# A change to a kernel

A Trainium2 kernel in raw Bass. Each change is traced through the code before it is run; then its result is given, and at the end why.

## The inputs

From the reference program:

~~~python
D_MODEL = 1024
BATCH = 1
SEQ = 256
DEPTH = 2
DEC_BATCH = 8
DEC_SEQ = 8
PAST_LEN = 2048
PAGE_SIZE = 128
A_HEADS = 8
A_HEAD = 64
A_WIDTH = A_HEADS * A_HEAD
LORA_W = 64
LORA_A = 64
LORA_G = 160
SHIFT_W = 3 * A_WIDTH + LORA_W + LORA_A + LORA_G
A_SPLITS = [A_WIDTH, 2 * A_WIDTH, 3 * A_WIDTH, 3 * A_WIDTH + LORA_W, 3 * A_WIDTH + LORA_W + LORA_A]
GN_EPS_A = 64e-5
B_HEADS = 8
B_DK = 64
B_DV = 128
B_QK = B_HEADS * B_DK
B_V = B_HEADS * B_DV
RET_W = 2 * B_QK + 2 * B_V
RET_CHUNK = 128
ROPE_BASE = 10000.0
GN_EPS_B = 1e-5
IN_W = SHIFT_W + RET_W + 2 * D_MODEL
D_FF = -(-8 * D_MODEL // (3 * 256)) * 256
RMS_EPS = 1e-6
kernel_name = 'hybrid_rwkv7_retention_decoder'
_drawn_inputs = setup_inputs
def setup_inputs(seed: int = 0) -> dict:
    key = jax.random.key(seed)
    ks = jax.random.split(key, 32)
    f32 = jnp.float32
    nrm = lambda k, shape, s: jax.random.normal(k, shape, f32) * s
    gain = lambda k, shape: 1.0 + 0.05 * jax.random.normal(k, shape, f32)
    return {
        'x_prompt': nrm(ks[0], (BATCH, SEQ, D_MODEL), 1.0),
        'x_sample': nrm(ks[1], (DEC_BATCH, DEC_SEQ, D_MODEL), 1.0),
        'state_wkv': nrm(ks[2], (DEPTH, DEC_BATCH, A_HEADS, A_HEAD, A_HEAD), 0.1),
        'state_ret': nrm(ks[3], (DEPTH, DEC_BATCH, B_HEADS, B_DK, B_DV), 0.1),
        'state_shift': nrm(ks[4], (DEPTH, DEC_BATCH, SHIFT_W), 1.0),
        'norm_mix_pre': gain(ks[5], (DEPTH, D_MODEL)),
        'w_in': nrm(ks[6], (DEPTH, D_MODEL, IN_W), D_MODEL ** -0.5),
        'mu_shift': jax.random.uniform(ks[7], (DEPTH, SHIFT_W), f32),
        'w0': jax.random.uniform(ks[8], (DEPTH, A_WIDTH), f32, -6.0, 0.0),
        'lora_w_up': nrm(ks[9], (DEPTH, LORA_W, A_WIDTH), 0.5 * LORA_W ** -0.5),
        'a0': nrm(ks[10], (DEPTH, A_WIDTH), 0.3),
        'lora_a_up': nrm(ks[11], (DEPTH, LORA_A, A_WIDTH), 0.5 * LORA_A ** -0.5),
        'lora_g_up': nrm(ks[12], (DEPTH, LORA_G, A_WIDTH), LORA_G ** -0.5),
        'k_k': 0.85 + 0.02 * jax.random.normal(ks[13], (DEPTH, A_WIDTH), f32),
        'k_a': gain(ks[14], (DEPTH, A_WIDTH)),
        'r_k': nrm(ks[15], (DEPTH, A_HEADS, A_HEAD), 0.1),
        'gn_a_gain': gain(ks[16], (DEPTH, A_WIDTH)),
        'gn_a_bias': nrm(ks[17], (DEPTH, A_WIDTH), 0.02),
        'w_out_a': nrm(ks[18], (DEPTH, A_WIDTH, D_MODEL), A_WIDTH ** -0.5),
        'gn_b_gain': gain(ks[19], (DEPTH, B_V)),
        'gn_b_bias': nrm(ks[20], (DEPTH, B_V), 0.02),
        'w_out_b': nrm(ks[21], (DEPTH, B_V, D_MODEL), B_V ** -0.5),
        'w_o': nrm(ks[22], (DEPTH, D_MODEL, D_MODEL), D_MODEL ** -0.5),
        'norm_mix_post': gain(ks[23], (DEPTH, D_MODEL)),
        'norm_ffn_pre': gain(ks[24], (DEPTH, D_MODEL)),
        'w_ffn_gate': nrm(ks[25], (DEPTH, D_MODEL, D_FF), D_MODEL ** -0.5),
        'w_ffn_up': nrm(ks[26], (DEPTH, D_MODEL, D_FF), D_MODEL ** -0.5),
        'w_ffn_down': nrm(ks[27], (DEPTH, D_FF, D_MODEL), D_FF ** -0.5),
        'norm_ffn_post': gain(ks[28], (DEPTH, D_MODEL)),
    }
def setup_inputs(seed=0):
    import zlib
    import numpy as np
    out = dict(_drawn_inputs(seed))
    spreads = {}
    factors = {'gn_a_bias': 3.285, 'gn_b_bias': 2.971}
    for name, (base, spread) in spreads.items():
        noise = np.random.default_rng([zlib.crc32(name.encode()), seed]).standard_normal(out[name].shape)
        drawn = base * np.exp(spread * noise) if base else spread * noise
        out[name] = __import__('jax').numpy.asarray(drawn.astype(out[name].dtype))
    for name, factor in factors.items():
        out[name] = (out[name] * factor).astype(out[name].dtype)
    return out
~~~

## The kernel

This version passes the check below. Parts that the changes do not touch are left out, as marked.

~~~python
import numpy as np
import concourse.bass as bass
from concourse import mybir
from concourse.alu_op_type import AluOpType as ALU
from contextlib import ExitStack
DEPTH, D, KT = 2, 1024, 8
TP, NSEQ, SEQ_S = 256, 8, 8
TS = NSEQ * SEQ_S
T = TP + TS
HP, C = 4, 64
NST = HP + 1
NCHUNK = TP // C
# ... lines 13 to 18 left out
T_ZA, T_QK, T_V, T_GATE, T_GAB = 0, 15, 23, 31, 39
# ... lines 20 to 30 left out
X_GROUP_OF = [i for i, (a, b) in enumerate(X_GROUPS) for _ in range(a, b)]
# ... lines 32 to 35 left out
for _n, _w in (("mix_pre", 8), ("mix_post", 8), ("ffn_pre", 8), ("ffn_post", 8), ("mu", ZA), ("w0", 4), ("a0", 4),
               ("k_k", 4), ("k_a", 4), ("r_k", 4), ("gna_g", 4), ("gna_b", 4), ("gnb_g", 8), ("gnb_b", 8)):
# ... lines 38 to 56 left out
PIECE_AT = {at: (n // 3, THIRDS[n % 3]) for n, at in enumerate((2, 5, 8, 12, 16, 20, 24, 28, 32, 37, 42, 48))}
# ... lines 58 to 70 left out
JOB_AT = {j: i + 1 for i, j in enumerate(JOBS)}
# ... lines 72 to 75 left out
V_AT, A_AT, P_AT = ({op: i + 1 for i, op in enumerate(ops)} for ops in (V_OPS, A_OPS, P_OPS))
SEQ = [("w", 0), ("u", 0), ("ys", 0), ("w", 1), ("u", 1), ("as0", SAMPLE), ("ys", 1), ("w", 2), ("as1", SAMPLE), ("u", 2),
       ("as2", SAMPLE), ("ys", 2), ("as3", SAMPLE), ("w", 3), ("w", SAMPLE), ("u", 3), ("u", SAMPLE), ("ys", 3), ("y", SAMPLE),
       ("s0", SAMPLE), ("s1", SAMPLE), ("s2", SAMPLE), ("s3", SAMPLE)]
# ... lines 80 to 84 left out
TAIL = [("gate", 0), ("s", 0), ("mean", 0), ("mean", 1), ("s", 1), ("gate", 1), ("s", 2), ("mean", 2), ("mean", 3), ("gate", 2),
        ("var", 0), ("var", 1), ("s", 3), ("var", 2), ("var", 3)]
BONUS_AFTER = [("as0", SAMPLE), ("as1", SAMPLE), ("as2", SAMPLE), ("as3", SAMPLE)]
TAIL_USES = [n for n in TAIL if n[0] not in ("s", "gate")]
SEQ_AT = {n: i + 1 for i, n in enumerate(SEQ)}
EVAC = [q for n in SEQ if n[0] not in ("as0", "as1", "as2") for q in ([("state", n[1]), n] if n[0] == "ys" else [n])]
EVAC_AT = {n: i + 1 for i, n in enumerate(EVAC)}
# ... lines 92 to 94 left out
OPS_AT = {n: i + 1 for i, n in enumerate(OPS)}
# ... lines 96 to 99 left out
BESIDE = {("u", 0): [("y'", 0), ("s'", 0)], ("as0", SAMPLE): [("w'", SAMPLE)], ("as1", SAMPLE): [("y'", SAMPLE)]}
for _c in range(1, NCHUNK):
    BESIDE |= {("ys", _c - 1): [("w'", _c)], ("w", _c): [("s'", _c)], ("u", _c): [("y'", _c)]}
# ... lines 103 to 109 stand in the diff
    ACT = mybir.ActivationFunctionType
    AX = mybir.AxisListType
    ctx = ExitStack()
    with ctx:
        def sb(name, cols, dt=F32):
            return ctx.enter_context(nc.sbuf_tensor(name, [128, cols], dt))
# ... lines 116 to 118 left out
        def at(name, kb, cols, dt=F32):
            assert kb * KB + cols * 4 <= 126 * KB
            return nc.alloc_sbuf_tensor_at(name, [128, cols], dt, offset=int(arena_base + kb * KB))
# ... lines 122 to 125 left out
        h_hi, h_lo = sb("h_hi", 8 * T + 64, F32R), sb("h_lo", 8 * T + 64, F32R)
# ... lines 127 to 136 left out
        sig, cs, p_in, p_prev, p_inv, a_gate, kk, tmp4 = (at(n, 5 * i, 4 * T) for i, n in enumerate(
            ("sig", "cs", "p_in", "p_prev", "p_inv", "a_gate", "kk", "tmp4")))
        xt, makt, e_sq, m_sq = (at(n, 5 * i, 1280) for i, n in enumerate(("xt", "makt", "e_sq", "m_sq")))
# ... lines 140 to 148 left out
        g_a, bonus = at("g_a", 99, 1280), at("bonus", 104, 1280)
# ... lines 150 to 158 left out
        w_v, s_v, w_vs = (at(n, kb, 256) for n, kb in (("w_v", 94), ("s_v", 95), ("w_vs", 96)))
        v_exp, u_exp = [at("v_exp0", 20, 256), at("v_exp1", 21, 256)], [at("u_exp0", 22, 256), at("u_exp1", 23, 256)]
        y_a, sq_a = at("y_a", 70, 1280), at("sq_a", 75, 1280)
# ... lines 162 to 170 left out
        v_sum, cross_sum = [at("v_sum0", 49.5, 5), at("v_sum1", 49.625, 5)], at("cross_sum", 49.75, 1)
        kdk, kexp = at("kdk", 90, 256), at("kexp", 91, 256)
# ... lines 173 to 179 stand in the diff
        tmp1 = at("tmp1", 106, T)
# ... lines 181 to 186 stand in the diff
        opened = dense + core[3:5]
        banks = core + [dense[2], dense[0], dense[1]]
# ... lines 189 to 200 left out
        def many(n, *names, unit=1):
            return [Signal(name, n, unit) for name in names]
# ... lines 203 to 212 left out
        dve_step, = many(DVE_STEPS, "dve_step")
        pool_step, = many(POOL_STEPS, "pool_step")
# ... lines 215 to 234 left out
        bonus_in, bonus_out, ya_ready = many(HP, "bonus_in", "bonus_out", "ya_ready")
        ret_upd_evac, = many(2 * HP, "ret_upd_evac")
        lora_done, lora_evac = many(12, "lora_done", "lora_evac")
# ... lines 238 to 244 stand in the diff
        round_v, = many(len(V_OPS), "round_v")
        round_a, = many(len(A_OPS), "round_a")
# ... lines 247 to 252 left out
        act_step, = many(ACT_STEPS, "act_step")
        seq_ops, = many(len(OPS), "seq_ops")
        rotated, = many(8, "rotated")
# ... lines 256 to 259 left out
        var_b, yb_high, yb_ready, m_ready = many(8, "var_b", "yb_high", "yb_ready", "m_ready")
        v_summed, v_centred, squared_b, root_b, yb_done = many(HP, "v_summed", "v_centred", "squared_b", "root_b", "yb_done")
# ... lines 262 to 291 left out
        def ch(t, c, lo=0, hi=T):
            return t[:, c * T + lo:c * T + hi]
# ... lines 294 to 318 left out
        ident, blk, pick, ones = (fx[:, o:o + 128] for o in (F_ID, F_BLK, F_PICK, F_ONES))
        i2 = fx[:, F_I2:F_I2 + C]
        def vec_of(layer):
            def vec(name, c, n=1):
                o = layer * NPV + PV[name][0] + c
                return pv[:, o:o + n]
# ... lines 325 to 343 left out
        def _(sp):
# ... lines 345 to 348 left out
            for i in range(4):
                cols = slice(2 * i * T, (2 * i + 2) * T)
                sp.dma_start(x[:, cols], x_t[:, cols]).then_inc(x_loaded[i], 16)
# ... lines 352 to 364 left out
            for i, (lo, hi) in enumerate(X_GROUPS):
# ... lines 366 to 369 left out
        def _(pool):
            def plus_one(t, s):
                return pool.tensor_tensor(pairs(t, s, C), pairs(t, s, C), bc(i2, 1, 4), ALU.add)
            def by_seq(t):
                return t.rearrange("p m (s t) -> p m s t", s=NSEQ)
            pool.memset(h_hi[:, 8 * T:].bitcast(F32), 0.0).then_inc(pad_ready, 1)
            pool.memset(h_lo[:, 8 * T:].bitcast(F32), 0.0).then_inc(pad_ready, 1)
            pool.wait_ge(fixed_loaded, 16)
            for layer in range(DEPTH):
# ... lines 379 to 403 left out
                steps = [0]
                def link(ins):
                    steps[0] += 1
                    ins.then_inc(pool_step.sem, 1)
                def rotate(i):
                    if i in (0, HP):
                        both = cos_sin[:, :].rearrange("p (a t) -> p a t", a=2)
                        link(pool.tensor_tensor(both, both, bc(root[:, :], 1, 2), ALU.mult))
                        pool.wait_ge(*pool_step(layer, steps[0]))
                    link(pool.tensor_tensor(ch(qk_rot, i), ch(qk_rot, i), cos_sin[:, T:2 * T], ALU.mult))
                    link(pool.tensor_tensor(rot_tmp[:, :], ch(qk_raw, i), cos_sin[:, 0:T], ALU.mult))
                    pool.wait_ge(*pool_step(layer, steps[0]))
                    pool.tensor_tensor(ch(qk_rot, i), ch(qk_rot, i), rot_tmp[:, :], ALU.add).then_inc(rotated.sem, 1)
                    pool.wait_ge(*rotated(layer, i + 1))
# ... lines 418 to 423 left out
                for h in range(HP):
                    s3 = s0_st[:, h * 512:(h + 1) * 512].rearrange("p (s c) -> p s c", s=NSEQ)
# ... lines 426 to 437 stand in the diff
                        pool.wait_ge(*seq_done(layer, SEQ_AT["s3", SAMPLE]))
                    elif hp >= 2:
                        pool.wait_ge(*mixed(layer, hp - 1))
                    sums = v_sum[hp % 2]
                    pool.tensor_tensor(v_cent[hp % 2][:, 0:512].rearrange("p (b h d) -> p b h d", b=2, h=2), v_pair(hp),
# ... lines 443 to 454 stand in the diff
            act.dma_start(pv[:, :].rearrange("p (d n) -> p d n", d=DEPTH), pvec.rearrange("d p n -> p d n")).then_inc(vec_loaded, 16)
            act.dma_start(fx[:, :], fixed).then_inc(fixed_loaded, 16)
# ... lines 457 to 467 left out
            def high_all(upto):
                while made[0] <= min(upto, DEPTH * NT - 1):
# ... lines 470 to 473 left out
                    act.activation(w_hi[n % RING][:, :], w_raw[n % RING][:, :], ACT.Copy).then_inc(hi_ready.sem, 1)
                    made[0] += 1
            def open_x(layer, k, gain, ready):
                for c in range(KT):
                    ready(c)
                    act.activation(ch(h_hi, c), ch(x, c), ACT.Copy, scale=vec_of(layer)(gain, c)).then_inc(h_high.sem, 1)
                    act.activation(ch(sq8, c), ch(x, c), ACT.Square).then_inc(x_squared.sem, 1)
# ... lines 481 to 490 left out
            for layer in range(DEPTH):
                vec = vec_of(layer)
                def high(upto, base=layer * NT):
                    high_all(base + upto)
                steps = [0]
                def inverse_root(dst, src, scale, bias=0.0):
                    steps[0] += 1
                    tables(LN_EXP)
                    act.activation(dst, src, ACT.Ln, bias=bias, scale=scale).then_inc(act_step.sem, 1)
                    act.wait_ge(*act_step(layer, steps[0]))
                    return act.activation(dst, dst, ACT.Exp, scale=-0.5)
                def eps(i):
                    return fx[:, F_EPS + i:F_EPS + i + 1]
                def norm_root(k):
                    act.wait_ge(*sum_done(layer, k))
                    inverse_root(root[:, :], core[0][:, 0:T], 1.0 / D, eps(0)).then_inc(rooted.sem, 1)
                def x_root(k):
                    act.wait_ge(*x_partial(layer, k))
                    act.activation(acc[:, :], core[0][:, 0:T], ACT.Copy).then_inc(x_parted.sem, 1)
# ... lines 510 to 512 left out
                    inverse_root(root[:, :], core[0][:, 0:T], 1.0 / D, eps(0)).then_inc(x_rooted.sem, 1)
# ... lines 514 to 523 left out
                def lora_out(n):
# ... lines 525 to 527 left out
                    if i < 4:
                        ins = act.activation(ch(sig, i), ps, ACT.Sigmoid, bias=vec("w0", i))
# ... lines 530 to 534 left out
                def keys(_):
                    act.wait_ge(*zs_ready(layer, 7))
                    for i in range(HP):
                        act.activation(ch(kk, i), ch(zs, 3 + i), ACT.Copy, scale=vec("k_k", i)).then_inc(kk_made.sem, 1)
                    act.wait_ge(*kk_made(layer, HP))
                    act.activation(tmp4[:, :], kk[:, :], ACT.Square).then_inc(kk_sq.sem, 1)
# ... lines 541 to 543 left out
                def qk(j):
                    act.wait_ge(*finished(layer, j))
                    high(j + RING)
                    act.activation(ch(qk_raw, j - T_QK), bank(j)[:, 0:T], ACT.Copy).then_inc(dense_evac_a.sem, 1)
# ... lines 548 to 555 left out
                act.activation(p_inv[:, :], cs[:, :], ACT.Exp, scale=DECAY).then_inc(exp_ready.sem, 1)
# ... lines 557 to 562 left out
                def values(j):
# ... lines 564 to 567 left out
                    act.activation(v_f[(j - T_V) % len(v_f)][:, :], bank(j)[:, 0:T], ACT.Copy).then_inc(v_feat.sem, 1)
                for i, slot in enumerate(ROUNDS, 1):
                    for job in map(named, slot.split()):
# ... lines 571 to 574 left out
                        if name == "kt":
                            p128 = round_bank(job)[:, :].rearrange("p (m c) -> p m c", m=4)
                            act.activation(pairs(makt, s, C), ar_of(p128, 0), ACT.Copy)
                            act.activation(pairs(mrk, s, C), ar_of(p128, 1), ACT.Copy).then_inc(round_a.sem, 1)
# ... lines 579 to 581 left out
                        act.activation(to, round_bank(job)[:, 0:256].rearrange("p (m c) -> p m c", m=4), ACT.Copy).then_inc(round_a.sem, 1)
                    if i in PIECE_AT and PIECE_AT[i][1][1] == KT:
                        values(T_V + PIECE_AT[i][0])
                def turned_values(h):
                    act.wait_ge(*v_turned(layer, h + 1))
                    vt = v_tok[:, 0:2048].rearrange("p (b c) -> p b c", b=2)
                    act.activation(vt[:, :, h * 128:(h + 1) * 128], core[4][:, 0:256].rearrange("p (b c) -> p b c", b=2), ACT.Copy)
                    own = slice(C * (h % 2), C * (h % 2) + C)
                    act.activation(v_sample(h // 2)[own], core[4][own, 256:384], ACT.Copy).then_inc(v_tok_ready.sem, 1)
                def aside(name, c):
# ... lines 592 to 594 left out
                    if name == "y'":
                        to = c4(y_a)[:, :, TP:T] if c == SAMPLE else c4(y_a)[:, :, c * C:(c + 1) * C]
# ... lines 597 to 602 left out
                    act.activation(to, ps, ACT.Copy).then_inc(aside_evac.sem, 1)
# ... lines 604 to 621 left out
                act.wait_ge(*rotated(layer, 8))
# ... lines 623 to 630 left out
                for what, i in TAIL:
                    if what == "gate" and i == 0:
                        gates(T_GATE, T_GATE + 1)
                    elif what == "gate":
                        act.wait_ge(*finished(layer, T_GATE + i))
                        high(T_GATE + i + RING)
                    elif what == "mean":
                        act.wait_ge(*cent_a(layer, i + 1))
                        act.activation(ch(sq_a, i), ch(y_a, i), ACT.Square).then_inc(squared_a.sem, 1)
                        tables(LN_EXP)
                    elif what == "var":
                        tables(LN_EXP)
                        act.wait_ge(*var_a(layer, i + 1))
                        act.activation(ch(sq_a, i), core[TAIL_USES.index((what, i)) % 2][:, 0:T], ACT.Ln, bias=eps(1), scale=1.0 / C)\
# ... lines 645 to 647 left out
                act.activation(sq_a[:, :], sq_a[:, :], ACT.Exp, scale=-0.5).then_inc(root_a.sem, 1)
# ... lines 649 to 653 left out
                nxt = T_GATE + 4
                gates(nxt - 1, nxt)
                def roots_b(hp):
# ... lines 657 to 667 stand in the diff
                        if hp:
                            act.wait_ge(*rets_stored[par](layer, hp))
                        act.dma_start(ret_tb[par][:, :], ret_t[layer, 2 * hp + par]).then_inc(rett_loaded[par].sem, 16)
                    if hp:
# ... lines 672 to 678 stand in the diff
                    for par in range(2):
                        act.dma_start(ret_s[layer, 2 * hp + par], ret_tb[par][:, :]).then_inc(rets_stored[par].sem, 16)
                assert nxt == T_WOA
                act.dma_start(ret_p[layer], retp[:, :]).then_inc(retp_stored.sem, 16)
                roots_b(HP - 1)
# ... lines 684 to 690 stand in the diff
                    for c in range(8):
                        high(before(c))
                        g = group0 + c
                        act.wait_ge(*finished(layer, g))
                        act.activation(ch(sq8, c), bank(g)[:, 0:T], ACT.Square).then_inc(y_squared.sem, 1)
                        act.activation(ch(y_out, c), bank(g)[:, 0:T], ACT.Copy, scale=vec(gain, c)).then_inc(dense_evac_a.sem, 1)
# ... lines 697 to 717 left out
                assert steps[0] == ACT_STEPS, steps
# ... lines 719 to 723 left out
        def _(dve):
            def low(layer, n):
                dve.wait_ge(*hi_ready(layer, n + 1))
                r = n % RING
                dve.tensor_tensor(w_lo[r][:, :], w_raw[r][:, :], w_hi[r][:, :].bitcast(F32), ALU.subtract).then_inc(low_made.sem, 1)
            def open_low(layer, c, at, gain):
                dve.wait_ge(*h_high(layer, at + c + 1))
                dve.scalar_tensor_tensor(ch(h_lo, c), ch(x, c), vec_of(layer)(gain, c), ch(h_hi, c).bitcast(F32), ALU.mult, ALU.subtract)\
# ... lines 732 to 741 left out
            for layer in range(DEPTH):
                vec = vec_of(layer)
                steps = [0]
                def link(ins):
                    steps[0] += 1
                    ins.then_inc(dve_step.sem, 1)
                    dve.wait_ge(*dve_step(layer, steps[0]))
                def split(hi, lo, src):
                    link(dve.tensor_copy(hi, src))
                    return dve.tensor_tensor(lo, src, hi.bitcast(F32), ALU.subtract)
                def norm_add(k, added, lows, after=None):
                    for c in range(KT):
                        dve.wait_ge(*y_squared(layer, (k - 1) * KT + c + 1))
                        if 0 < c < KT - 1:
                            ins = dve.tensor_tensor(acc[:, :], ch(sq8, 0) if c == 1 else acc[:, :], ch(sq8, c), ALU.add)
# ... lines 757 to 764 left out
                    done = 0
                    for i, (lo, hi) in enumerate(X_GROUPS):
# ... lines 767 to 769 left out
                        dve.tensor_tensor(xs, xs, y, ALU.add).then_inc(added.sem, 1)
# ... lines 771 to 787 left out
                def shifted(j):
# ... lines 789 to 800 left out
                    dve.scalar_tensor_tensor(ch(zs, j, TP, T).rearrange("p (s t) -> p s t", s=NSEQ), seqs(diff), vec("mu", j), seqs(z),
                        ALU.mult, ALU.add).then_inc(zs_ready.sem, 1)
# ... lines 803 to 812 left out
                dve.tensor_tensor(sig[:, :], cs[:, :], sig[:, :], ALU.subtract).then_inc(cum_ready.sem, 1)
# ... lines 814 to 830 left out
                for i in range(HP):
                    dve.scalar_tensor_tensor(ch(bonus, i), ch(zr, i), vec("r_k", i), ch(zk, i), ALU.mult, ALU.mult).then_inc(bonus_in.sem, 1)
# ... lines 833 to 856 left out
                for i in range(HP):
                    dve.wait_ge(*bonus_sum(layer, i + 1))
                    dve.tensor_tensor(ch(bonus, i), core[i][:, 0:T], ch(zv, i), ALU.mult).then_inc(bonus_out.sem, 1)
# ... lines 860 to 867 left out
                for i, job in ((i, named(t)) for i, slot in enumerate(ROUNDS, 1) for t in slot.split()):
# ... lines 869 to 888 left out
                    else:
                        t = pairs(xt if name == "dt" else x_sq, s, C)
                        dve.tensor_tensor(t, t, p64, ALU.subtract).then_inc(round_v.sem, 1)
# ... lines 892 to 906 left out
                def after_step(step):
# ... lines 908 to 910 left out
                    if name == "w":
                        if c == 0:
                            dve.tensor_copy(h4(w), pv64("w'", c)).then_inc(seq_evac.sem, 1)
                        else:
                            dve.wait_ge(*aside_evac(layer, ASIDE_AT["w'", c]))
                            dve.tensor_tensor(h4(w), pv64("w", c), h4(w_vs if c == SAMPLE else w_v), ALU.add).then_inc(seq_evac.sem, 1)
# ... lines 917 to 920 left out
                    elif name == "ys":
# ... lines 922 to 924 left out
                        if c:
                            link(dve.tensor_tensor(h4(s_st), h4(s_st), h4(s_v), ALU.add))
                            link(dve.tensor_tensor(h4(s_st), h4(s_st), pv64("s", c), ALU.add))
                        else:
                            link(dve.tensor_tensor(h4(s_st), pv64("s", c), h4(s_v), ALU.add))
                        dve.tensor_tensor(h4(s_st), h4(s_st), decay, ALU.mult).then_inc(seq_evac.sem, 1)
                        y = c4(y_a)[:, :, c * C:(c + 1) * C]
                        dve.tensor_tensor(y, y, pv64("y", c), ALU.add).then_inc(seq_evac.sem, 1)
# ... lines 933 to 936 left out
                    elif name == "y":
                        y = c4(y_a)[:, :, TP:T]
                        dve.wait_ge(*aside_evac(layer, ASIDE_AT["y'", c]))
                        link(dve.tensor_tensor(y, y, ar_of(h4(asr, 128), 1), ALU.add))
                        dve.tensor_tensor(y, y, pv64("y", c), ALU.add).then_inc(seq_evac.sem, 1)
                    elif name in ("s0", "s1", "s2", "s3"):
# ... lines 943 to 945 left out
                        for q in range(2):
                            part = st[:, 256 * q:256 * q + 256]
                            link(dve.tensor_tensor(part, part, of_v[q][:, 0:256], ALU.add))
                            ins = dve.tensor_tensor(part, part, of_u[q][:, 0:256], ALU.add)
# ... lines 950 to 953 left out
                def gate_bonus(i):
                    dve.scalar_tensor_tensor(ch(bonus, i), ch(bonus, i), vec("gna_b", i), ch(g_a, i), ALU.add, ALU.mult).then_inc(bonus_gated.sem, 1)
# ... lines 956 to 961 left out
                def gate(j):
                    dve.wait_ge(*finished(layer, j))
                    dve.tensor_tensor(gate_of(j), bank(j)[:, 0:T], root[:, :], ALU.mult).then_inc(dense_evac_v.sem, 1)
                def make_qexp(hp):
                    dve.wait_ge(*rotated(layer, hp + 1))
# ... lines 967 to 970 left out
                def gain_ya(i):
                    dve.wait_ge(*squared_a(layer, i + 1))
                    dve.scalar_tensor_tensor(ch(y_a, i), ch(y_a, i), vec("gna_g", i), ch(g_a, i), ALU.mult, ALU.mult).then_inc(y_gated.sem, 1)
                for what, i in TAIL:
                    if what == "gate":
                        gate(T_GATE + i)
                    elif what == "s":
                        after_step((f"s{i}", SAMPLE))
                    elif what == "mean":
                        ps = core[TAIL_USES.index((what, i)) % 2][:, 0:T]
                        dve.wait_ge(*mean_a(layer, i + 1))
                        dve.scalar_tensor_tensor(ch(y_a, i), ps, -1.0 / C, ch(y_a, i), ALU.mult, ALU.add).then_inc(cent_a.sem, 1)
# ... lines 983 to 992 left out
                gate(T_GATE + 3)
                dve.memset(sts[:, :], 0.0).then_inc(sts_clear.sem, 1)
                dve.wait_ge(*sts_clear(layer, 1))
                def sum_values(hp):
                    sums = v_sum[hp % 2]
                    link(dve.tensor_reduce(sums[:, 0:4].rearrange("p (b h) -> p b h", b=2), v_pair(hp), AX.X, ALU.add))
                    link(dve.tensor_reduce(sums[:, 4:5], v_sample(hp), AX.X, ALU.add))
                    dve.tensor_scalar(sums[:, 0:5], sums[:, 0:5], -1.0 / 128, None, ALU.mult).then_inc(v_summed.sem, 1)
# ... lines 1001 to 1013 stand in the diff
                    ins.then_inc(yb_done.sem, 1)
                dve.wait_ge(*dmask_loaded(layer, 1))
                for hp in range(HP):
                    dve.wait_ge(*scores(layer, hp + 1))
                    link(dve.tensor_reduce(cross_sum[:, :], core[2][:, 384:512], AX.X, ALU.add))
                    link(dve.tensor_scalar(cross_sum[:, :], cross_sum[:, :], -1.0 / 128, None, ALU.mult))
                    link(dve.tensor_scalar(cross[:, :], core[2][:, 384:512], cross_sum[:, 0:1], None, ALU.add))
                    for par in range(2):
                        d = dmask[:, (2 * hp + par) * TP:(2 * hp + par + 1) * TP]
                        own = slice(C * par, C * par + C)
                        s2 = st[:, par * 384:(par + 1) * 384]
                        link(dve.tensor_tensor(s2[:, 0:TP], core[par][:, 0:TP], d, ALU.mult))
                        link(dve.tensor_tensor(s2[:, TP:384], core[par][:, TP:384], d[:, 0:128], ALU.mult))
# ... lines 1027 to 1031 left out
                    for par in range(2):
                        own = slice(C * par, C * par + C)
# ... lines 1034 to 1039 left out
                    dve.wait_ge(*scored(layer, hp + 1))
                    fill = T_GATE + 7 + 5 * hp
                    if hp == 0:
# ... lines 1043 to 1059 stand in the diff
                    dve.wait_ge(*mixed_evac(layer, hp + 1))
                    if hp + 1 < HP:
                        make_qexp(hp + 1)
# ... lines 1063 to 1075 stand in the diff
                    for par in range(2):
                        dve.wait_ge(*rett_loaded[par](layer, hp + 1))
                        for q, of in enumerate((slice(0, 256), slice(256, 512))):
                            ins = dve.scalar_tensor_tensor(ret_tb[par][:, of], ret_tb[par][:, of], GAMMA8[2 * hp + par],
                                                           (core[par], core[3 + par])[q][:, 0:256], ALU.mult, ALU.add)
# ... lines 1081 to 1084 left out
                    gate(nxt + 4)
                    low(layer, fill + 4)
                dve.wait_ge(*gate_ready(layer, T_WOA - T_GATE))
                done = 0
                for g in range(G_WOA, G_WOB):
# ... lines 1090 to 1094 left out
                    if g == G_WOA + 1:
                        finish_yb(HP - 1)
                    if g in (G_WOA, G_WOA + 3, G_WOA + 4):
# ... lines 1098 to 1104 stand in the diff
                for c in range(8):
                    g = G_WOB + c
                    dve.wait_ge(*finished(layer, g))
                    dve.tensor_tensor(tmp1[:, :], bank(g)[:, 0:T], ch(s_gb, c), ALU.mult).then_inc(dense_evac_v.sem, 1)
                    dve.wait_ge(*evacuated_by(layer, g))
                    link(dve.tensor_tensor(tmp1[:, :], tmp1[:, :], ch(s_ga, c), ALU.add))
# ... lines 1111 to 1140 left out
                assert steps[0] == DVE_STEPS, steps
        @block.tensor
        def _(pe):
            pe.wait_ge(fixed_loaded, 16)
            pe.wait_ge(pad_ready, 2)
            for layer in range(DEPTH):
                def mm(out, lhsT, rhs, start=True, stop=True):
                    return pe.matmul(out, lhsT, rhs, start=start, stop=stop)
# ... lines 1149 to 1162 left out
                def tile(j, blocks, act_hi, act_lo, ready=None, end=tile_used):
                    pe.wait_ge(*low_ready(layer, j))
                    for b, g, k, first, last in blocks:
# ... lines 1166 to 1169 left out
                        for n, (w, which) in enumerate(parts(j, b)):
                            ins = mm(bank(g)[:, 0:T], w, ch((act_hi, act_lo)[which], k), first and n == 0, last and n == 2)
# ... lines 1172 to 1175 left out
                def piece(j, lo, hi):
                    tile(j, [(k, j, k, k == 0, k == KT - 1) for k in range(lo, hi)], h_hi, h_lo, end=tile_used if hi == KT else None)
                def plain(j, g, ready=None, act=(h_hi, h_lo)):
                    tile(j, [(k, g, k, k == 0, k == KT - 1) for k in range(KT)], *act, ready=ready)
                def norm_sum(k):
# ... lines 1181 to 1183 left out
                    mm(core[0][:, 0:T], ones, ch(sq8, KT - 1), False, True).then_inc(sum_done.sem, 1)
                def x_sum(k, half):
                    pe.wait_ge(*x_squared(layer, (k - 1) * KT + 4 * half + 4))
# ... lines 1187 to 1191 left out
                def x_pick(k):
                    pe.wait_ge(*x_parted(layer, k))
                    mm(core[0][:, 0:T], pick, acc[:, :]).then_inc(x_summed.sem, 1)
# ... lines 1195 to 1214 left out
                def lora_mm(n):
# ... lines 1216 to 1226 left out
                    else:
                        mm(ps, lora_w[:, 512 + c:512 + c + 128], zs[:, T:2 * T], True, False)
                        if n == len(LORA) - 1:
                            for m in range(8, len(LORA)):
                                rows = slice(32 * (LORA[m] - 8), 32 * (LORA[m] - 8) + 32)
                                mm(core[m % 5][:, 0:T], lora_w[rows, 1024:1152], zs[rows, 2 * T:3 * T], False, True).then_inc(lora_done.sem, 1)
                        return
                    ins.then_inc(lora_done.sem, 1)
                for what, i in ZPLAN:
# ... lines 1236 to 1240 left out
                    elif what == "sum":
                        pe.wait_ge(*kk_sq(layer, 1))
                        pe.wait_ge(*lora_evac(layer, 12))
                        for i in range(HP):
                            mm(core[i][:, 0:T], blk, ch(tmp4, i)).then_inc(kk_sum.sem, 1)
# ... lines 1246 to 1248 left out
                for i in range(HP):
                    pe.wait_ge(*bonus_in(layer, i + 1))
                    mm(core[i][:, 0:T], blk, ch(bonus, i)).then_inc(bonus_sum.sem, 1)
# ... lines 1252 to 1335 left out
                def done(ins):
# ... lines 1337 to 1344 left out
                for name, c in SEQ:
# ... lines 1346 to 1381 left out
                    elif name == "w":
# ... lines 1383 to 1395 left out
                        done(ins)
                    elif name == "u":
# ... lines 1398 to 1401 left out
                        done(ins)
                    elif name in ("ys", "y"):
# ... lines 1404 to 1413 left out
                        done(ins)
# ... lines 1415 to 1419 left out
                def sample_state(h):
# ... lines 1421 to 1427 left out
                    for of, keys, spread, crossed in ((of_v, tk[:, 0:C], v_exp, 1), (of_u, tk[:, C:2 * C], u_exp, 0)):
                        for q in range(2):
                            for half in range(2):
                                rows, to = slice(C * half + 32 * q, C * half + 32 * q + 32), C * (half ^ crossed)
                                ins = mm(of[q][to:to + C, 0:256], keys[rows], spread[h % 2][rows, :])
                    done(ins)
                for what, i in TAIL:
# ... lines 1435 to 1437 left out
                    if what == "gate":
# ... lines 1439 to 1445 left out
                    if what == "mean":
                        if i == 0:
                            evac("y", SAMPLE)
                        mm(ps, blk, ch(y_a, i)).then_inc(mean_a.sem, 1)
                    else:
                        pe.wait_ge(*cent_a(layer, i + 1))
                        mm(ps, blk, ch(sq_a, i)).then_inc(var_a.sem, 1)
                nxt = T_GATE + 4
                plain(nxt - 1, nxt - 1)
                pe.wait_ge(*log_a(layer, HP))
                def fill(n, at):
                    for j in range(at, at + n):
                        plain(j, j)
                    return at + n
# ... lines 1460 to 1466 stand in the diff
                    q, k = ch(qk_rot, hp), ch(qk_rot, 4 + hp)
                    if hp:
                        pe.wait_ge(*ret_upd_evac(layer, 2 * hp))
                    halves_of = [slice(C * par, C * par + C) for par in range(2)]
                    for par, own in enumerate(halves_of):
                        mm(core[par][:, 0:TP], k[own, 0:128], q[own, 0:TP])
                    for par, own in enumerate(halves_of):
                        mm(core[par][:, TP:384], k[own, 128:TP], q[own, 128:TP])
                    for par, own in enumerate(halves_of):
                        mm(core[par][own, 384:448], k[own, TP:T], q[own, TP:T])
# ... lines 1477 to 1484 left out
                    for u in range(2):
                        for j in range(4):
                            of = slice((2 * j + u) * 128, (2 * j + u + 1) * 128)
                            ins = mm(core[2][32 * j:32 * j + 32, 384:512], q_exp[:, (2 * j + u) * 32:(2 * j + u + 1) * 32],
# ... lines 1489 to 1492 left out
                    nxt = fill(FILL[0], nxt)
# ... lines 1494 to 1498 left out
                    for par in range(2):
                        ps, s2 = core[3 + par], st[:, par * 384:(par + 1) * 384]
                        mm(ps[:, 0:TP], vc[par], s2[:, 0:TP], True, False)
                        mm(ps[:, 128:TP], vc[2 + par], s2[:, TP:384], False, True)
                    both = core[3][:, TP:TP + 2 * TS]
                    mm(both, vc[4], sts[:, :], True, False)
                    mm(both, cross[:, :], rc_small[:, hp * 128:(hp + 1) * 128], False, True).then_inc(mixed.sem, 1)
                    nxt = fill(FILL[1], nxt)
                    pe.wait_ge(*mixed_evac(layer, hp + 1))
                    for b in range(2):
                        for par in range(2):
                            mm(core[2][C * par:C * par + C, 0:128], kdk[:, b * 128 + par * C:b * 128 + (par + 1) * C],
                               v_block(2 * hp + par, b), b == 0, b == 1)
                    for q in range(2):
                        for par in range(2):
                            own = slice(C * par + 32 * q, C * par + 32 * q + 32)
                            ins = mm((core[par], core[3 + par])[q][:, 0:256], v_sample(hp)[own], kexp[own, :])
                    ins.then_inc(ret_upd.sem, 1)
                    nxt = fill(FILL[2], nxt)
                assert nxt == T_WOA
                pe.wait_ge(*ret_upd_evac(layer, 2 * HP))
                variances(HP - 1)
                pe.wait_ge(*ya_ready(layer, HP))
                for i in range(4):
                    tile(T_WOA + i, [(4 * half + k, G_WOA + 2 * i + half, k, k == 0, k == 3) for half in range(2)
                                     for k in range(4)], ya_hi, ya_lo)
                opening(T_WOB, G_WOB, yb_ready, 0, [u for u in OPEN_FIRST if u[0] not in ('sum', 'pick')])
# ... lines 1526 to 1530 left out
                def cycle(n, g, k0, last, act, ready=None):
# ... lines 1532 to 1535 left out
                    for one, k in both:
# ... lines 1537 to 1540 left out
                        for m, (w, which) in enumerate(parts(T_GU + n, 4 * (k - k0) + one)):
                            ins = mm(bank(g + one)[:, 0:T], w, ch(act[which], k), k == 0 and m == 0, k == last and m == 2)
# ... lines 1543 to 1599 left out
    for hp in range(HP):
        for par in range(2):
# ... lines 1602 to 1610 left out
    for hp in range(HP):
        rc[:, R_KE + hp * NSEQ:R_KE + (hp + 1) * NSEQ] = np.exp(lg[2 * hp + head] * (SEQ_S - 1.0 - i % SEQ_S))[:, None] / 8 * own_seq
    u, par = np.arange(64) // 32, np.arange(64) % 32 // 16
    rc[:, R_QX:] = (head[:, None] == par[None, :]) & (u[None, :] == np.arange(64)[None, :] % 16 // 8)
    return fixed, rm, trig, rc.astype(f)
def layout(v):
# ... lines 1617 to 1632 left out
    def cols(q):
# ... lines 1634 to 1681 left out
~~~

## The check

Each version is built for the chip and then run in the instruction-level simulator with its race detector on. The run must end, and the outputs must be finite and agree with the reference within bounds. A version can fail by a data race, a semaphore race, a deadlock, NaN or inf, wrong values, a read of memory that it has not written, or a refusal by the build. The simulator fills memory that was never written with NaN and refuses most reads of bytes that still belong to an earlier tile.

## Change 1, to the kernel above

~~~diff
--- before.py
+++ after.py
@@ -103,7 +103,7 @@
 ASIDE = [n for step in SEQ for n in BESIDE.get(step, [])]
 ASIDE_AT = {n: i + 1 for i, n in enumerate(ASIDE)}
 FILL = (2, 2, 1)
-ACT_STEPS, DVE_STEPS, POOL_STEPS = 13, 235, 20
+ACT_STEPS, DVE_STEPS, POOL_STEPS = 13, 243, 18
 def program(nc, x_t, wts, pvec, lora, shift0, fixed, rmask, trig, rconst, wkv_st, ret_d, ret_t,
             y_t, wkv_p, wkv_s, ret_p, ret_s, shift_o):
     F32, F32R = mybir.dt.float32, mybir.dt.float32r
@@ -173,7 +173,8 @@
         ret_tb = [at("ret_t0", 95, 512), at("ret_t1", 97, 512)]
         dmask = at("dmask", 109, R_DQ)
         st, sts, q_exp, cross = at("st", 119, 768), at("sts", 122, 128), at("q_exp", 122.5, 256), at("cross", 123.5, 128)
-        o_b, sq_b = at("o_b", 70, 2560), at("sq_b", 99, 2560)
+        o_pair = [at(f"o_pair{hp}", kb, 2 * T) for hp, kb in enumerate((92, 20, 24, 28))]
+        sq_pair = [at("sq_pair0", 99, 2 * T), at("sq_pair1", 101.5, 2 * T)]
         m_hi, m_lo = at("m_hi", 0, 8 * T, F32R), at("m_lo", 10, 8 * T, F32R)
         f_hi, f_lo = at("f_hi", 0, FK * T, F32R), at("f_lo", 27.5, FK * T, F32R)
         y_out, sq8 = at("y_out", 85, 8 * T), at("sq8", 95, 8 * T)
@@ -181,6 +182,10 @@
         acc = at("acc", 119, T)
         silu_g = [at("silu_g0", 70, T), at("silu_g1", 72, T)]
         up_g = [at("up_g0", 74, T), at("up_g1", 76, T)]
+        def o_of(i):
+            return o_pair[i // 2][:, i % 2 * T:(i % 2 + 1) * T]
+        def sq_of(i):
+            return sq_pair[i // 2 % 2][:, i % 2 * T:(i % 2 + 1) * T]
         dense = [ctx.enter_context(nc.psum_tensor(f"dense{i}", [128, 512], F32)) for i in range(3)]
         core = [ctx.enter_context(nc.psum_tensor(f"core{i}", [128, 512], F32)) for i in range(5)]
         wide = dense + core[1:5]
@@ -238,7 +243,6 @@
         kk_sum, kk_max, bonus_sum, mean_a, cent_a, squared_a, var_a, log_a = many(
             HP, "kk_sum", "kk_max", "bonus_sum", "mean_a", "cent_a", "squared_a", "var_a", "log_a")
         kk_root, root_a = many(1, "kk_root", "root_a")
-        ya_sum, = many(2, "ya_sum")
         kk_made, bonus_gated, y_gated = many(HP, "kk_made", "bonus_gated", "y_gated")
         k_ready, b_ready = many(1, "k_ready", "b_ready")
         round_done, = many(len(JOBS), "round_done")
@@ -426,12 +430,6 @@
                     pool.tensor_tensor(s3, s3, bc(seq_decay[:, h * NSEQ:(h + 1) * NSEQ], 2, C), ALU.mult).then_inc(old_decayed.sem, 1)
                 for i in range(6, 8):
                     rotate(i)
-                def finish_ya(half):
-                    cols = slice(2 * half * T, (2 * half + 2) * T)
-                    y = y_a[:, cols]
-                    link(pool.tensor_tensor(y, y, sq_a[:, cols], ALU.mult))
-                    pool.wait_ge(*pool_step(layer, steps[0]))
-                    pool.tensor_tensor(y, y, bonus[:, cols], ALU.add).then_inc(ya_sum.sem, 1)
                 for hp in range(HP):
                     pool.wait_ge(*v_summed(layer, hp + 1))
                     if hp == 0:
@@ -443,12 +441,6 @@
                                        bc(sums[:, 0:4].rearrange("p (b h) -> p b h", b=2), 3, 128), ALU.add)
                     pool.tensor_tensor(v_cent[hp % 2][:, 512:640].rearrange("p (a d) -> p a d", a=1),
                                        v_sample(hp).rearrange("p (a d) -> p a d", a=1), bc(sums[:, 4:5], 2, 128), ALU.add).then_inc(v_centred.sem, 1)
-                    if hp == 0:
-                        pool.wait_ge(*root_a(layer, 1))
-                        pool.wait_ge(*bonus_gated(layer, HP))
-                        pool.wait_ge(*y_gated(layer, HP))
-                        finish_ya(0)
-                        finish_ya(1)
                 assert steps[0] == POOL_STEPS, steps
         @block.scalar
         def _(act):
@@ -657,11 +649,11 @@
                     tables(LN_EXP)
                     for par in range(2):
                         act.wait_ge(*var_b(layer, 2 * hp + par + 1))
-                        ins = act.activation(ch(sq_b, 2 * hp + par), core[3 + par][:, 0:T], ACT.Ln, bias=eps(2), scale=1.0 / 128)
+                        ins = act.activation(sq_of(2 * hp + par), core[3 + par][:, 0:T], ACT.Ln, bias=eps(2), scale=1.0 / 128)
                         steps[0] += 1
                         ins.then_inc(act_step.sem, 1)
                     act.wait_ge(*act_step(layer, steps[0]))
-                    s2 = sq_b[:, 2 * hp * T:(2 * hp + 2) * T]
+                    s2 = sq_pair[hp % 2][:, :]
                     act.activation(s2, s2, ACT.Exp, scale=-0.5).then_inc(root_b.sem, 1)
                 for hp in range(HP):
                     for par in range(2):
@@ -672,7 +664,7 @@
                         roots_b(hp - 1)
                     gates(nxt, nxt + FILL[0])
                     act.wait_ge(*mixed_evac(layer, hp + 1))
-                    act.activation(sq_b[:, 2 * hp * T:(2 * hp + 2) * T], o_b[:, 2 * hp * T:(2 * hp + 2) * T], ACT.Square).then_inc(squared_b.sem, 1)
+                    act.activation(sq_pair[hp % 2][:, :], o_pair[hp][:, :], ACT.Square).then_inc(squared_b.sem, 1)
                     gates(nxt + FILL[0], nxt + sum(FILL))
                     nxt += sum(FILL)
                     act.wait_ge(*ret_upd_evac(layer, 2 * hp + 2))
@@ -684,7 +676,7 @@
                 for i in range(8):
                     if i % 2 == 0:
                         act.wait_ge(*yb_done(layer, i // 2 + 1))
-                    act.activation(ch(h_hi, i), ch(o_b, i), ACT.Copy).then_inc(yb_high.sem, 1)
+                    act.activation(ch(h_hi, i), o_of(i), ACT.Copy).then_inc(yb_high.sem, 1)
                     high(T_WOA + 2 + i // 2)
                 high(T_WO + 2 - 1)
                 def project_out(before, after, group0, gain, k):
@@ -1001,13 +993,19 @@
                 dve.wait_ge(*v_tok_ready(layer, 8))
                 sum_values(0)
                 def finish_ya(i):
-                    dve.wait_ge(*ya_sum(layer, i // 2 + 1))
+                    if i == 0:
+                        dve.wait_ge(*root_a(layer, 1))
+                        dve.wait_ge(*bonus_gated(layer, HP))
+                        dve.wait_ge(*y_gated(layer, HP))
+                    y = ch(y_a, i)
+                    link(dve.tensor_tensor(y, y, ch(sq_a, i), ALU.mult))
+                    link(dve.tensor_tensor(y, y, ch(bonus, i), ALU.add))
                     split(ch(ya_hi, i), ch(ya_lo, i), ch(y_a, i)).then_inc(ya_ready.sem, 1)
                 def finish_yb(hp):
                     dve.wait_ge(*root_b(layer, hp + 1))
                     for i in (2 * hp, 2 * hp + 1):
-                        o = ch(o_b, i)
-                        link(dve.scalar_tensor_tensor(o, o, vec("gnb_g", i), ch(sq_b, i), ALU.mult, ALU.mult))
+                        o = o_of(i)
+                        link(dve.scalar_tensor_tensor(o, o, vec("gnb_g", i), sq_of(i), ALU.mult, ALU.mult))
                         if i == 0:
                             dve.wait_ge(*gate_ready(layer, 8))
                         ins = dve.scalar_tensor_tensor(o, o, vec("gnb_b", i), ch(s_gate, i), ALU.add, ALU.mult)
@@ -1043,17 +1041,13 @@
                         low(layer, T_GATE + 6)
                     low(layer, fill)
                     nxt = T_GATE + 4 + sum(FILL) * hp
-                    if hp == 0:
-                        finish_ya(0)
-                        gate(nxt)
-                        finish_ya(1)
-                    else:
-                        gate(nxt)
+                    gate(nxt)
+                    if hp:
                         finish_yb(hp - 1)
                     low(layer, fill + 1)
                     gate(nxt + 1)
                     dve.wait_ge(*mixed(layer, hp + 1))
-                    o2 = o_b[:, 2 * hp * T:(2 * hp + 2) * T].rearrange("p (a t) -> p a t", a=2)
+                    o2 = o_pair[hp][:, :].rearrange("p (a t) -> p a t", a=2)
                     for par in range(2):
                         link(dve.tensor_copy(o2[:, par, 0:TP], core[3 + par][:, 0:TP]))
                     dve.tensor_copy(o2[:, :, TP:T], core[3][:, TP:TP + 2 * TS].rearrange("p (a t) -> p a t", a=2)).then_inc(mixed_evac.sem, 1)
@@ -1063,13 +1057,10 @@
                         if hp:
                             dve.wait_ge(*v_centred(layer, hp))
                         sum_values(hp + 1)
-                    if hp == 0:
-                        for i in (2, 3):
-                            finish_ya(i)
-                        dve.wait_ge(*ya_ready(layer, HP))
                     gate(nxt + 2)
                     low(layer, fill + 2)
                     gate(nxt + 3)
+                    finish_ya(hp)
                     low(layer, fill + 3)
                     dve.wait_ge(*ret_upd(layer, hp + 1))
                     link(dve.tensor_copy(retp[:, 128 * hp:128 * (hp + 1)], core[2][:, 0:128]))
@@ -1098,7 +1089,7 @@
                         for _ in range(3 if done < 6 else 2):
                             if done < 8:
                                 dve.wait_ge(*yb_high(layer, done + 1))
-                                dve.tensor_tensor(ch(h_lo, done), ch(o_b, done), ch(h_hi, done).bitcast(F32), ALU.subtract).then_inc(yb_ready.sem, 1)
+                                dve.tensor_tensor(ch(h_lo, done), o_of(done), ch(h_hi, done).bitcast(F32), ALU.subtract).then_inc(yb_ready.sem, 1)
                                 done += 1
                 assert done == 8
                 dve.wait_ge(*evacuated_by(layer, G_WOB - 1))
@@ -1460,7 +1451,7 @@
                 def variances(hp):
                     pe.wait_ge(*squared_b(layer, hp + 1))
                     for par in range(2):
-                        mm(core[3 + par][:, 0:T], ones, ch(sq_b, 2 * hp + par)).then_inc(var_b.sem, 1)
+                        mm(core[3 + par][:, 0:T], ones, sq_of(2 * hp + par)).then_inc(var_b.sem, 1)
                 pe.wait_ge(*rotated(layer, 8))
                 evac("s3", SAMPLE)
                 for hp in range(HP):
~~~

### Trace

1. Hunks in order.
- Constants: DVE_STEPS 235→243, POOL_STEPS 20→18.
- Buffers: `o_b` (70 KB) and `sq_b` (99 KB), 10 KB each, become four `o_pair` at 92, 20, 24, 28 and two `sq_pair` at 99, 101.5, each 2T = 640 columns.
- Helpers `o_of`, `sq_of`.
- Signal `ya_sum` removed.
- Pool: `finish_ya` and its waits on `root_a`, `bonus_gated`, `y_gated` removed.
- ACT: `roots_b`, Square and the `h_hi` copy renamed to the pair buffers.
- DVE: `finish_ya(i)` now does the multiply and the add; `finish_yb` uses the helpers; `finish_ya` moves to one call per `hp` after `gate(nxt + 3)`; the `ya_ready` self-wait goes; `o2` and the `h_lo` subtraction are renamed.
- PE: `variances` is renamed.

2. Step counts. DVE `finish_ya` gains two `link` calls and runs for i = 0..3, so 235 + 8 = 243. On Pool the old `finish_ya` linked once per half, two in all, so 20 − 2 = 18. Independently, `rotate` gives 8×2 plus one for i = 0 and one for i = 4, which is 18. Both asserts hold, and the signals sized by these constants keep the right base in layer 1.

3. Shapes and bounds. T = 320, so a pair is 640×4 = 2560 bytes = 2.5 KB. `i % 2 * T` parses as (i%2)·T: i = 0 gives 0:320, i = 3 gives 320:640, i = 7 gives 320:640 of `o_pair[3]`. `o2` rearranges 640 into 2×320. The highest end is 104 KB, below the 126 KB assert. Every operand is SBUF fp32 except unchanged PSUM sources and the fp32r splits; all start at partition 0, so the two-input DVE instructions read from one quadrant.

4. Layout against printed neighbours. `o_pair0` is 92–94.5: `kexp` ends at 92, `ret_t0` starts at 95. It covers `w_v` (94–95). `o_pair1` is 20–22.5, over `v_exp0`, `v_exp1` and half of `u_exp0`. `o_pair2` is 24–26.5 and `o_pair3` is 28–30.5, over the old `p_inv`, `a_gate` range. `sq_pair` covers 99–104, exactly `g_a`. `bonus` at 104–109 and `y_a`/`sq_a` at 70–80 are no longer covered.

5. Can `o_pair0` destroy live `w_v`? `w_v` is read by DVE at `h4(w_vs if c == SAMPLE else w_v)`, in the sequence before `after_step(("s3", SAMPLE))`. The write to `o_pair0` is on DVE after `mixed(layer, 1)`. The ACT writes to `w_v` precede those reads through `aside_evac`. Ordered.

6. Can `o_pair1` destroy `v_exp` or `u_exp` under a PE read? The last reader is `sample_state(3)`, whose end feeds the s3 step. PE executes `evac("s3", SAMPLE)` before the retention loop, and DVE writes `o_pair1` only after `mixed(layer, 2)`, a later PE instruction. PE matmuls complete in order. Closed by that chain.

7. The Square of hp = 0 writes `sq_pair0` over `g_a`. Formerly DVE waited `ya_sum`, hence `y_gated`, before `mixed_evac(1)`; now it does not. Are the `g_a` reads of `gate_bonus` and `gain_ya` finished? Both are DVE instructions issued before the copy that increments `mixed_evac`. The Trainium skill states the VectorE queue is strict FIFO, and its DRAIN account has the next op wait for the pipe to empty. Several self-waits also follow: `sum_values(0)` links and the cross_sum links, each met by a later DVE completion. The ACT wait `mixed_evac(layer, hp + 1)` therefore comes after the `g_a` reads.

8. Reuse of `sq_pair[hp % 2]`. At hp = 2, Square rewrites `sq_pair0` after `mixed_evac(3)`. Its readers were PE `variances(0)`, ACT `roots_b(0)` and DVE `finish_yb(0)`. `finish_yb(0)` runs in the hp = 1 trip, with its `sq_of` reads linked, before `mixed_evac(2)`. `roots_b(0)` waits `var_b(2)` in ACT's hp = 1 trip. At hp = 3, `sq_pair1`: `finish_yb(1)` runs in the hp = 2 trip before `mixed_evac(3)`, and Square waits `mixed_evac(4)`. Last: `finish_yb(3)` runs at `G_WOA + 1` after `root_b(4)`, and nothing rewrites `sq_pair1` until `sq8`. Two slots suffice.

9. New DVE `finish_ya`. At i = 0 it waits `root_a(1)`, `bonus_gated(4)`, `y_gated(4)`: these cover ACT's Exp on all of `sq_a`, all four `bonus` slices and all four `y_a` slices, so i = 1..3 need none. Multiply and add are both linked, so `split` reads completed bytes. `split` links the high copy before the subtraction. Values match the Pool form: y·sq_a + bonus.

10. Longer lives. `y_a`, `sq_a`, `bonus` are now read until the hp = 3 trip. Is 70–80 or 104–109 rewritten in between? The former occupants there, `o_b` and `sq_b`, moved away. `tmp1` (106–107.25) is written at `G_WOB` by DVE, after the linked reads of `finish_ya(3)`. `silu_g`, `up_g`, `sq8` come later still. `dmask` begins at 109, where `bonus` ends.

11. Removed Pool waits. Does `v_cent[1]` now get written too early? Pool still waits `v_summed(2)`, produced by DVE after `mixed_evac(1)`. For hp ≥ 2 it waits `mixed(hp − 1)`, which frees the slot. `v_centred` still increments once per trip, and Pool has no remaining access to `y_a` or `bonus` here.

12. Deadlock. DVE in trip 0 waits `root_a` after `gate(nxt + 3)`. ACT issues that Exp before its retention loop, depending on TAIL work DVE has already done. PE needs `ya_ready(4)` only after `assert nxt == T_WOA`; DVE supplies the fourth in trip 3, before `ret_upd(4)`, and PE reaches `ret_upd` without it. The removed DVE self-wait on `ya_ready` was the only other printed wait. No cycle.

13. `o_pair` to the output projection. ACT copies `o_of(i)` after `yb_done(i // 2 + 1)`; DVE subtracts after `yb_high(done + 1)`. `y_out` (85–95) covers `o_pair0`, but ACT writes it only after WO groups finish, behind the WOB matmuls that wait on `yb_ready`. `m_hi`/`m_lo` end at 20; `f_hi`/`f_lo` belong to the FFN.

14. Places of `ya_hi`, `ya_lo`, `v_cent`, `v_tok`, `qk_rot`, `s_gate`, `s_ga`, `s_gb` stand on left-out lines; whether any lies in 20–30.5 or 92–94.5 cannot be checked.

15. Weighing. Counts, slot reuse, waits and values all close. The riskiest access is ACT's Square into `sq_pair` over `g_a`, closed by `act.wait_ge(*mixed_evac(layer, hp + 1))` with in-order DVE completion. The residual risk is an unseen tenant of the new `o_pair` addresses. The forecast is that the version passes.

Verdict before the run: it passes the check (chance of passing: 83 in 100).

### Result

The version passed the check. It also gave the right result on a Trainium2 chip.

## Why change 1 passed

A near version read memory that it had not written, or went out of bounds:

~~~text
RuntimeError: Attempt to read data for sbuf tensor dmask_121 (id: 100) accessed memory that's potentially conflicting with
  - o_pair0_126 (line 121, 
~~~

From that version to this one:

~~~diff
--- before.py
+++ after.py
@@ -174,5 +174,5 @@
         dmask = at("dmask", 109, R_DQ)
         st, sts, q_exp, cross = at("st", 119, 768), at("sts", 122, 128), at("q_exp", 122.5, 256), at("cross", 123.5, 128)
-        o_pair = [at(f"o_pair{hp}", kb, 2 * T) for hp, kb in enumerate((113.75, 116.25, 92, 70))]
+        o_pair = [at(f"o_pair{hp}", kb, 2 * T) for hp, kb in enumerate((92, 20, 24, 28))]
         sq_pair = [at("sq_pair0", 99, 2 * T), at("sq_pair1", 101.5, 2 * T)]
         m_hi, m_lo = at("m_hi", 0, 8 * T, F32R), at("m_lo", 10, 8 * T, F32R)
@@ -1048,6 +1048,4 @@
                     gate(nxt + 1)
                     dve.wait_ge(*mixed(layer, hp + 1))
-                    if hp == 0:
-                        dve.wait_ge(*rotated(layer, 8))
                     o2 = o_pair[hp][:, :].rearrange("p (a t) -> p a t", a=2)
                     for par in range(2):
~~~

The easiest place to break was the address of the four `o_pair` tiles, each 2.5 KB and written while the `hp` loop still reads older tiles.

`dmask` starts at 109. Its slices `(2 * hp + par) * TP` to `(2 * hp + par + 1) * TP` reach column 2048, so the bytes that these slices read span 109 to 117 KB, and every trip reads its own part.

The near version put `o_pair0` at 113.75 to 116.25, on columns 1216 to 1856 of `dmask`. DVE fills that tile in trip 0, while trip 2 reads columns 1024 to 1536 and trip 3 reads 1536 to 2048. The message names this pair: a read of `dmask` against `o_pair0`. Likely the read is trip 2's, since the message does not name the trip. That version's `o_pair1`, at 116.25, also lay on the last 0.75 KB of these slices.

The line that keeps it right is `enumerate((92, 20, 24, 28))`: no result tile lies in 109 to 117. Of the old tenants, `w_v` has been read before s3, and `v_exp`/`u_exp` before PE leaves `evac("s3", SAMPLE)`; not all uses of `p_inv`, `a_gate` and `kk` are printed, so for them the pass has to speak. The dropped `rotated(layer, 8)` wait ordered rotation work only and could not protect later `dmask` reads.

The rule, that bytes still to be read must not be given to a new tile, comes from the code's addresses and the message.

The trace in hindsight. The forecast was right. Steps 4 to 6 decided it: new addresses, old tenants, last reads; steps 7 and 8 close `sq_pair`.

Step 4 is false in two places. "It covers `w_v` (94–95)": `o_pair0` ends at 94.5, so it covers half. "over the old `p_inv`, `a_gate` range": `o_pair3` at 28 to 30.5 also reaches 0.5 KB of `kk`, which starts at 30. Neither changes the finding.

Step 14 rested on left-out lines; the pass settles that no unseen tenant of 20–30.5 or 92–94.5 breaks the check. Step 13's order of `y_out` after the WO groups also rests on a call not printed. Step 10 gave only the start of `dmask`, 109, not its end at 117 or later.

To carry over. When a change moves loop results to hand-set SBUF addresses, work out the byte range that later trips still read of each table, such as a mask sliced by `hp`, and check that no result written in an earlier trip falls inside it.
